# A change to a kernel

A Trainium2 kernel in Tile for eight cores. Each change is traced through the code before it is run; then its result is given, and at the end why.

## The inputs

From the reference program:

~~~python
D_MODEL = 2048
BATCH = 1
SEQ = 1024
DEPTH = 1
N_META = 16
D_ATTN = D_MODEL // 2
D_LRU = D_MODEL // 2
N_HEADS = 8
HEAD_DIM = D_ATTN // (2 * N_HEADS)
V_DIM = 2 * HEAD_DIM
N_LRU_BLOCKS = 8
LRU_BLOCK = D_LRU // N_LRU_BLOCKS
CONV_WIDTH = 4
LRU_C = 8.0
N_BUCKETS = 32
MAX_DISTANCE = 128
Q_BLOCK = 128
NORM_EPS = 1e-6
SUBLN_EPS = 1e-5
D_IN = 4 * D_ATTN + 2 * D_LRU
NEG_INF = -1e30
kernel_name = "hymba_diffattn_rglru_block"
_first_inputs = setup_float32
_narrow_inputs = setup_float32
~~~

The reference program's inputs, by name, type and shape, before any split over the cores:

~~~text
x: bfloat16 [1, 1024, 2048]
meta_tokens: bfloat16 [16, 2048]
rel_bias: bfloat16 [32, 8]
norm_g: bfloat16 [1, 2048]
w_in: bfloat16 [1, 2048, 6144]
conv_w: bfloat16 [1, 4, 1024]
conv_b: bfloat16 [1, 1024]
w_a: bfloat16 [1, 8, 128, 128]
b_a: bfloat16 [1, 1024]
w_x: bfloat16 [1, 8, 128, 128]
b_x: bfloat16 [1, 1024]
lru_lambda: bfloat16 [1, 1024]
lam_q1: bfloat16 [1, 64]
lam_k1: bfloat16 [1, 64]
lam_q2: bfloat16 [1, 64]
lam_k2: bfloat16 [1, 64]
subln_g: bfloat16 [1, 128]
w_out: bfloat16 [1, 2048, 2048]
final_g: bfloat16 [2048]
~~~

## The kernel

This version passes the check below.

~~~python
import math
import numpy as np
from concourse import mybir
import concourse.bass as bass
from concourse.masks import make_identity
BF = mybir.dt.bfloat16
F32 = mybir.dt.float32
ACT = mybir.ActivationFunctionType
ALU = mybir.AluOpType
AX = mybir.AxisListType
G = [list(range(8))]
W8 = ("core_a", "core_b", "hbm")
D = 2048
KT = 16
NM = 16
NT = 8
def input_shard_spec():
    return {
        "rel_bias": (None, W8),
        "conv_w": (None, None, W8),
        "conv_b": (None, W8),
        "b_a": (None, W8),
        "b_x": (None, W8),
        "lru_lambda": (None, W8),
        "w_a": (None, W8, None, None),
        "w_x": (None, W8, None, None),
        "w_out": (None, None, W8),
        "final_g": (W8,),
    }
def buckets():
    d = np.arange(128)
    big = 16 + (np.log(np.maximum(d, 1).astype(np.float32) / np.float32(16)) / np.float32(math.log(8.0)) * np.float32(16)).astype(np.int32)
    return np.where(d < 16, d, np.minimum(big, 31))
def kernel(tc, ins, outs):
    nc = tc.nc
    out = outs[0]
    x = ins["x"][0]
    from contextlib import ExitStack
    es = ExitStack()
    with es:
        cst = es.enter_context(tc.sbuf_pool(name="cst", bufs=1))
        wk = es.enter_context(tc.sbuf_pool(name="wk", bufs=2))
        ps = es.enter_context(tc.psum_pool(name="ps", bufs=4))
        att_all = [cst.tile([128, 8, 128], BF, name=f"att_all{j}") for j in range(NT)]
        CH = [(0, 2), (2, 5), (5, 8)]
        rec_all = [cst.tile([128, 8, (b - a) * 128], BF, name=f"rec_all{i}") for i, (a, b) in enumerate(CH)]
        z_all = [cst.tile([128, 8, 129], F32, name=f"z_all{j}") for j in range(NT)]
        cc = es.enter_context(tc.collective(replica_groups=G, shared_outs=[t[:] for t in att_all + rec_all + z_all], sems=19))
        sems = list(cc.sems)
        def allgather(dst, src):
            s = sems.pop()
            inc = cc.remote_dma_broadcast_einops(dst[:], src, remote_sem=s, repeat="R p f -> S p R f")
            cc.wait_inc(s, inc, acquire=[dst[:]])
        es.enter_context(tc.manual_schedule(engines={mybir.EngineType.PE, mybir.EngineType.SP, mybir.EngineType.Pool}))
        ident = cst.tile([128, 128], BF, name="ident")
        make_identity(nc, ident[:])
        identf = cst.tile([128, 128], F32, name="identf")
        make_identity(nc, identf[:])
        anti = cst.tile([128, 128], BF, name="anti")
        nc.gpsimd.memset(anti[:], 0.0)
        nc.gpsimd.affine_select(out=anti[:], in_=anti[:], compare_op=ALU.not_equal, fill=1.0, base=-127,
                                pattern=[[1, 128]], channel_multiplier=1)
        ones = cst.tile([128, 128], F32, name="ones")
        nc.vector.memset(ones[:], 1.0)
        mhalf = cst.tile([128, 1], F32, name="mhalf")
        nc.vector.memset(mhalf[:], -0.5)
        xts = {}
        def load_x(j):
            t = wk.tile([128, D], BF, name="xt", bufs=5)
            nc.sync.dma_start(out=t[:], in_=x[j * 128:(j + 1) * 128, :])
            xts[j] = t
        wt = cst.tile([128, KT, 6, 128], BF, name="wt")
        wv = ins["w_in"][0].rearrange("(k p) (s c) -> p k s c", p=128, s=6)
        def load_w(s):
            nc.sync.dma_start(out=wt[:, :, s, :], in_=wv[:, :, s, bass.ds(pid * 128, 128)])
        pr = cst.tile([24, 128], BF, name="pr")
        xm = wk.tile([128, D], BF, name="xt", bufs=5)
        lams = cst.tile([128, 4, 64], BF, name="lams")
        rb_row = cst.tile([1, 32], BF, name="rb_row")
        wa = cst.tile([128, 2, 128], BF, name="wa")
        nc.scalar.dma_start(out=xm[0:NM, :], in_=ins["meta_tokens"][:, :])
        nc.scalar.dma_start(out=pr[0:16, :], in_=ins["norm_g"][0].rearrange("(k p) -> k p", p=128))
        nc.scalar.dma_start(out=rb_row[:], in_=ins["rel_bias"][:, :].rearrange("a b -> b a"))
        load_x(0)
        load_x(1)
        pid = nc.sync.partition_id()
        load_w(1)
        load_w(0)
        load_x(2)
        load_x(3)
        load_x(4)
        load_w(2)
        load_w(3)
        load_w(4)
        load_w(5)
        nc.gpsimd.dma_start(out=pr[16:20, :], in_=ins["conv_w"][0])
        for i, n in enumerate(["conv_b", "b_a", "b_x", "lru_lambda"]):
            nc.gpsimd.dma_start(out=pr[20 + i:21 + i, :], in_=ins[n][:, :])
        nc.gpsimd.dma_start(out=wa[:, 0, :], in_=ins["w_a"][0, 0])
        nc.gpsimd.dma_start(out=wa[:, 1, :], in_=ins["w_x"][0, 0])
        sg_row = cst.tile([1, 128], BF, name="sg_row")
        nc.sync.dma_start(out=sg_row[:], in_=ins["subln_g"][:, :])
        for i, n in enumerate(["lam_q1", "lam_k1", "lam_q2", "lam_k2"]):
            nc.sync.dma_start(out=lams[:, i, :], in_=ins[n][0].partition_broadcast(128))
        rb = cst.tile([1, 32], F32, name="rb")
        nc.gpsimd.tensor_copy(rb[:], rb_row[:])
        nc.gpsimd.tensor_scalar(rb[:], rb[:], rb[:, 31:32], None, ALU.subtract)
        rtab = cst.tile([1, 367], BF, name="rtab")
        nc.gpsimd.memset(rtab[:], 0.0)
        nc.gpsimd.memset(rtab[:, 240:367], -1e30)
        bk = buckets()
        for bi in range(31):
            ds_ = np.nonzero(bk == bi)[0]
            lo, hi = 239 - int(ds_[-1]), 240 - int(ds_[0])
            nc.gpsimd.tensor_copy(rtab[:, lo:hi], rb[:, bi:bi + 1].to_broadcast([1, hi - lo]))
        bwin = cst.tile([128, 240], BF, name="bwin")
        rsrc = rtab[:]
        nc.gpsimd.dma_start(out=bwin[:], in_=bass.AP(rsrc.tensor, rsrc.offset, [[rsrc.ap[0][0], 1], [1, 128], [1, 240]]))
        prg = ps.tile([128, 16], BF, name="bk")
        nc.tensor.transpose(prg[:], pr[0:16, :], ident[0:16, 0:16])
        gcol = cst.tile([128, KT], F32, name="gcol")
        nc.vector.tensor_copy(gcol[:], prg[:])
        def fold_g(s, ns=1, eng=None):
            for k in range(KT):
                w_ = wt[:, k, s:s + ns, :]
                (eng or nc.vector).tensor_scalar(w_, w_, gcol[:, k:k + 1], None, ALU.mult)
        hT = cst.tile([128, KT, 1040], BF, name="hT")
        rs = cst.tile([128, NT + 1, 4], F32, name="rs")
        RB = cst.tile([128, 1040], F32, name="RB")
        junk = cst.tile([128, D // 2], BF, name="junk")
        def transp(src, n, col, early):
            for g in range(2):
                tp = ps.tile([128, 8, 128], BF, name="bk") if not early else ps.tile([128, 16, 128], BF, name="s", bufs=2)
                for i in range(8):
                    k = g * 8 + i
                    nc.tensor.transpose(tp[:, i, 0:n], src[0:n, k * 128:(k + 1) * 128], ident[0:n, 0:n])
                dst = hT[:, g * 8:(g + 1) * 8, col:col + n]
                if g == 0:
                    nc.scalar.copy(dst, tp[:, 0:8, 0:n])
                else:
                    nc.vector.tensor_copy(dst, tp[:, 0:8, 0:n])
        dgs = {}
        def stats(src, n, i):
            ss, r = rs[0:n, i, 0:1], rs[0:n, i, 1:2]
            for q in range(2):
                sc, acc = src[0:n, q * 1024:(q + 1) * 1024], rs[0:n, i, 2 + q:3 + q]
                nc.scalar.activation(junk[0:n, :], sc, ACT.Square, accum_out=acc)
            nc.vector.tensor_tensor(ss, rs[0:n, i, 2:3], rs[0:n, i, 3:4], ALU.add)
            nc.vector.tensor_scalar(ss, ss, 1.0 / D, 1e-6, ALU.mult, ALU.add)
            yield 2
            nc.gpsimd.tensor_tensor(r, ss, mhalf[0:n, :], ALU.pow)
            nc.vector.tensor_scalar(rs[0:n, i, 2:3], r, 0.5, None, ALU.mult)
            dg = wk.tile([128, 128], F32, name="dg", bufs=3)
            nc.vector.tensor_scalar(dg[0:n, 0:n], identf[0:n, 0:n], r, None, ALU.mult)
            dgs[i] = dg
        def rowb(n, i, col):
            dg = dgs[i]
            bp = ps.tile([128, n], F32, name="bk")
            nc.tensor.matmul(bp[:], lhsT=ones[0:n, :], rhs=dg[0:n, 0:n], start=True, stop=True)
            nc.scalar.copy(RB[:, col:col + n], bp[:])
        kT = cst.tile([128, 1040], BF, name="kT")
        qT = cst.tile([128, 1024], BF, name="qT")
        V = cst.tile([128, NT, 128], BF, name="V")
        Vm = cst.tile([NM, 128], BF, name="Vm")
        SG = cst.tile([128, NT, 128], BF, name="SG")
        uT = cst.tile([128, 3 + 1040], BF, name="uT")
        nc.vector.memset(uT[:, 0:3], 0.0)
        def proj_T(s, c0, n, evac, pre=None):
            p = ps.tile([128, n], F32, name="bk")
            for k in range(KT):
                nc.tensor.matmul(p[:], lhsT=wt[:, k, s, :], rhs=hT[:, k, c0:c0 + n], start=k == 0, stop=k == KT - 1)
                if k == 7:
                    yield
            if pre:
                pre()
            evac(p)
        def proj_vg(j):
            p = ps.tile([128, 256], F32, name="bk")
            for k in range(KT):
                nc.tensor.matmul(p[:], lhsT=hT[:, k, NM + j * 128:NM + (j + 1) * 128], rhs=wt[:, k, 2:4, :], start=k == 0, stop=k == KT - 1)
            nc.vector.tensor_scalar(V[:, j, :], p[:, 0:128], rs[:, j, 1:2], None, ALU.mult)
            tg = wk.tile([128, 128], F32, name="tg")
            nc.scalar.activation(tg[:], p[:, 128:256], ACT.Tanh, scale=rs[:, j, 2:3])
            nc.vector.scalar_tensor_tensor(SG[:, j, :], tg[:], 1.0, p[:, 128:256], ALU.add, ALU.mult)
        def proj_vmeta():
            p = ps.tile([NM, 128], F32, name="bk")
            for k in range(KT):
                nc.tensor.matmul(p[:], lhsT=hT[:, k, 0:NM], rhs=wt[:, k, 2, :], start=k == 0, stop=k == KT - 1)
            nc.vector.tensor_scalar(Vm[:], p[:], rs[0:NM, NT, 1:2], None, ALU.mult)
        hprev = [None]
        hs, gls = {}, {}
        def lru_a(ci):
            a0, b0 = CH[ci]
            s0 = 0 if ci == 0 else NM + a0 * 128
            s1 = NM + b0 * 128
            n = s1 - s0
            cv = wk.tile([128, 400], F32, name="cv", bufs=1)[:, 0:n]
            cvb = wk.tile([128, 400], BF, name="cvb")[:, 0:n]
            nc.scalar.activation(cv, uT[:, s0:s0 + n], ACT.Identity, scale=cw[0], bias=cb)
            nc.vector.scalar_tensor_tensor(cv, uT[:, s0 + 1:s0 + 1 + n], cw[1], cv, ALU.mult, ALU.add)
            nc.vector.scalar_tensor_tensor(cv, uT[:, s0 + 2:s0 + 2 + n], cw[2], cv, ALU.mult, ALU.add)
            nc.vector.scalar_tensor_tensor(cvb, uT[:, s0 + 3:s0 + 3 + n], cw[3], cv, ALU.mult, ALU.add)
            yield 2
            pa = ps.tile([128, n], F32, name="bk")
            nc.tensor.matmul(pa[:], lhsT=wa[:, 0, :], rhs=cvb, start=True, stop=True)
            px = ps.tile([128, n], F32, name="bk")
            nc.tensor.matmul(px[:], lhsT=wa[:, 1, :], rhs=cvb, start=True, stop=True)
            ta = wk.tile([128, 400], F32, name="ta", bufs=1)[:, 0:n]
            ti = wk.tile([128, 400], F32, name="ti", bufs=1)[:, 0:n]
            nc.scalar.activation(ta, pa[:], ACT.Tanh, scale=0.5, bias=hba)
            nc.scalar.activation(ti, px[:], ACT.Tanh, scale=0.5, bias=hbx)
            a = wk.tile([128, 400], F32, name="a", bufs=1)[:, 0:n]
            nc.scalar.activation(a, ta, ACT.Exp, scale=m4, bias=m4)
            nc.scalar.activation(ta, ta, ACT.Tanh, scale=p4, bias=p4)
            a2 = wk.tile([128, 400], F32, name="cv", bufs=1)[:, 0:n]
            nc.scalar.activation(a2, a, ACT.Square)
            nc.vector.scalar_tensor_tensor(a2, a2, 1.0, ta, ALU.add, ALU.mult)
            nc.scalar.activation(a2, a2, ACT.Sqrt)
            if ci == 0:
                nc.vector.memset(a2[:, 0:1], 1.0)
            nc.vector.scalar_tensor_tensor(ti, ti, 1.0, cvb, ALU.add, ALU.mult)
            nc.vector.scalar_tensor_tensor(ti, ti, 0.5, a2, ALU.mult, ALU.mult)
            h = wk.tile([128, 400], F32, name="hs", bufs=1)[:, 0:n]
            nc.vector.tensor_tensor_scan(h, a, ti, 0.0 if hprev[0] is None else hprev[0], ALU.mult, ALU.add)
            hl = wk.tile([128, 1], F32, name="hl")
            nc.vector.tensor_copy(hl[:], h[:, n - 1:n])
            hprev[0] = hl[:]
            yield 2
            while ci not in gls:
                yield 1
            gl = gls[ci]
            nr = (b0 - a0) * 128
            off = n - nr
            tg = wk.tile([128, 400], BF, name="tgl", bufs=1)[:, 0:nr]
            nc.scalar.activation(tg, gl, ACT.Tanh, scale=0.5)
            nc.vector.scalar_tensor_tensor(tg, tg, 1.0, gl, ALU.add, ALU.mult)
            rc = wk.tile([128, 384], BF, name="rc")[:, 0:nr]
            nc.vector.scalar_tensor_tensor(rc, h[:, off:off + nr], 0.5, tg, ALU.mult, ALU.mult)
            yield 2
            allgather(rec_all[ci], rc)
        def attention(j):
            L = 128 * (j + 1)
            N = L + NM
            split = N > 1024
            S, X = [], []
            for m in range(2):
                S.append(ps.tile([128, 1024], F32, name="s", bufs=2))
                X.append(ps.tile([128, NM], F32, name="bk") if split else None)
            segs = [([S[0][:, c:min(c + 512, N)], S[1][:, c:min(c + 512, N)]], c, min(512, N - c)) for c in range(0, min(N, 1024), 512)]
            if split:
                segs.append(([X[0][:], X[1][:]], 1024, NM))
            wc = max(0, 128 * j - 96)
            win = [(wc, N - wc, 240 - (N - wc))]
            for dst, c, w in segs:
                for m in range(2):
                    pr_ = slice(64 * m, 64 * m + 64)
                    hit = any(max(c, wc) < min(c + w, wc + ww) for wc, ww, _ in win)
                    nc.tensor.matmul(dst[m], lhsT=qT[pr_, j * 128:(j + 1) * 128], rhs=kT[pr_, c:c + w], start=True, stop=not hit)
            for wc, ww, b0 in win:
                for dst, c, w in segs:
                    lo, hi = max(c, wc), min(c + w, wc + ww)
                    if lo >= hi:
                        continue
                    for m in range(2):
                        nc.tensor.matmul(dst[m][:, lo - c:hi - c], lhsT=anti[:], rhs=bwin[:, b0 + lo - wc:b0 + hi - wc],
                                         start=False, stop=True)
            M = min(N, 1024)
            st = wk.tile([128, 16], F32, name="ast", bufs=4)
            E = []
            for m in range(2):
                nm = st[:, m:m + 1]
                nc.vector.reduce_max(nm, S[m][:, 0:M], axis=AX.X, negate=True)
                if split:
                    nc.vector.reduce_max(st[:, 4 + m:5 + m], X[m][:], axis=AX.X, negate=True)
                    nc.vector.tensor_tensor(nm, nm, st[:, 4 + m:5 + m], ALU.min)
                e = wk.tile([128, 1040], BF, name=f"e{m}")
                nc.scalar.activation(e[:, 0:M], S[m][:, 0:M], ACT.Exp, bias=nm, accum_out=st[:, 2 + m:3 + m])
                if split:
                    nc.scalar.activation(e[:, M:N], X[m][:], ACT.Exp, bias=nm, accum_out=st[:, 6 + m:7 + m])
                    nc.vector.tensor_tensor(st[:, 2 + m:3 + m], st[:, 2 + m:3 + m], st[:, 6 + m:7 + m], ALU.add)
                E.append(e)
            l1, l2 = st[:, 2:3], st[:, 3:4]
            nc.vector.reciprocal(st[:, 8:9], l2)
            nc.vector.scalar_tensor_tensor(st[:, 9:10], l1, nlam[:], st[:, 8:9], ALU.mult, ALU.mult)
            nc.vector.scalar_tensor_tensor(st[:, 10:11], l1, 1e-5, l1, ALU.mult, ALU.mult)
            P = E[0]
            nc.vector.tensor_scalar(E[1][:, 0:N], E[1][:, 0:N], st[:, 9:10], None, ALU.mult)
            nc.vector.tensor_tensor(P[:, 0:N], E[1][:, 0:N], E[0][:, 0:N], ALU.add)
            yield 4 if j < 4 else 5
            PT = wk.tile([128, NT, 128], BF, name="PT")
            PTm = wk.tile([NM, 128], BF, name="PTm")
            b = 0
            while b <= j:
                nb = min(4, j + 1 - b)
                tp = ps.tile([128, 4, 128], BF, name="bk")
                for i in range(nb):
                    nc.tensor.transpose(tp[:, i, :], P[:, NM + (b + i) * 128:NM + (b + i + 1) * 128], ident[:])
                if b == 0:
                    nc.scalar.copy(PT[:, b:b + nb, :], tp[:, 0:nb, :])
                else:
                    nc.vector.tensor_copy(PT[:, b:b + nb, :], tp[:, 0:nb, :])
                b += nb
            tp = ps.tile([NM, 128], BF, name="bk")
            nc.tensor.transpose(tp[:], P[:, 0:NM], ident[:])
            nc.vector.tensor_copy(PTm[:], tp[:])
            yield 2
            O = ps.tile([128, 128], F32, name="bk")
            for b in range(j + 1):
                nc.tensor.matmul(O[:], lhsT=PT[:, b, :], rhs=V[:, b, :], start=b == 0, stop=False)
            nc.tensor.matmul(O[:], lhsT=PTm[:], rhs=Vm[:], start=False, stop=True)
            sq = wk.tile([128, 128], BF, name="sq")
            nc.scalar.activation(sq[:], O[:], ACT.Square, accum_out=st[:, 11:12])
            nc.vector.scalar_tensor_tensor(st[:, 12:13], st[:, 11:12], 1.0 / 128, st[:, 10:11], ALU.mult, ALU.add)
            nc.gpsimd.tensor_tensor(st[:, 14:15], st[:, 12:13], mhalf[:], ALU.pow)
            nc.vector.tensor_tensor(st[:, 13:14], st[:, 14:15], rs[:, j, 1:2], ALU.mult)
            an = wk.tile([128, 128], BF, name="an")
            nc.vector.scalar_tensor_tensor(an[:], O[:], st[:, 13:14], SG[:, j, :], ALU.mult, ALU.mult)
            yield 3
            tp = ps.tile([128, 128], BF, name="bk")
            nc.tensor.transpose(tp[:], an[:], ident[:])
            at = wk.tile([128, 128], BF, name="at")
            nc.vector.tensor_scalar(at[:], tp[:], gsub[:], None, ALU.mult)
            yield 1
            allgather(att_all[j], at[:])
        wo = cst.tile([128, KT, 256], BF, name="wo")
        xs = cst.tile([128, NT, 256], BF, name="xs")
        fg = cst.tile([128, 256], BF, name="fg")
        def load_out():
            nc.sync.dma_start(out=wo[:], in_=ins["w_out"][0].rearrange("(k p) c -> p k c", p=128))
            nc.sync.dma_start(out=xs[:], in_=x.rearrange("(t p) d -> p t d", p=128)[:, :, bass.ds(pid * 256, 256)])
            nc.sync.dma_start(out=fg[:], in_=ins["final_g"][:].partition_broadcast(128))
        ops = {}
        def outproj(j):
            ci = [i for i, (a, b) in enumerate(CH) if a <= j < b][0]
            o = (j - CH[ci][0]) * 128
            p = ps.tile([128, 256], F32, name="bk")
            for r in range(8):
                nc.tensor.matmul(p[:], lhsT=rec_all[ci][:, r, o:o + 128], rhs=wo[:, 8 + r, :], start=r == 0, stop=False)
            for r in range(8):
                nc.tensor.matmul(p[:], lhsT=att_all[j][:, r, :], rhs=wo[:, r, :], start=False, stop=r == 7)
            ops[j] = p
        def outpost(j):
            p = ops[j]
            y = wk.tile([128, 256], F32, name="y")
            nc.vector.tensor_tensor(y[:], p[:], xs[:, j, :], ALU.add)
            z = wk.tile([128, 129], F32, name="z")
            sq = wk.tile([128, 256], BF, name="ysq", bufs=1)
            nc.scalar.activation(sq[:], y[:], ACT.Square, accum_out=z[:, 128:129])
            nc.vector.tensor_tensor(z[:, 0:128].bitcast(BF), y[:], fg[:], ALU.mult)
            allgather(z_all[j], z[:])
        def final(j):
            st = wk.tile([128, 2], F32, name="fst")
            zf = z_all[j][:]
            nc.vector.reduce_sum(st[:, 0:1], zf[:, :, 128], axis=AX.X)
            nc.vector.tensor_scalar(st[:, 0:1], st[:, 0:1], 1.0 / D, 1e-6, ALU.mult, ALU.add)
            nc.gpsimd.tensor_tensor(st[:, 1:2], st[:, 0:1], mhalf[:], ALU.pow)
            zz = z_all[j][:].bitcast(BF)[:, :, 0:256]
            nc.vector.tensor_scalar(zz, zz, st[:, 1:2], None, ALU.mult)
            nc.sync.dma_start(out=out[0, j * 128:(j + 1) * 128, :].rearrange("p (r c) -> p r c", r=8), in_=zz)
        secs = []
        def tick():
            for e in list(secs):
                e[1] -= 1
                if e[1] <= 0:
                    try:
                        e[1] = next(e[0]) or 1
                    except StopIteration:
                        secs.remove(e)
        def begin(gen, key):
            secs.append([gen, next(gen) or 1, key])
        def need(key):
            while any(e[2] == key for e in secs):
                tick()
        def unit(gen):
            for _ in gen:
                tick()
            tick()
        def cols(ci, meta):
            a, b = CH[ci]
            return (0 if ci == 0 and meta else NM + a * 128), NM + b * 128
        def X(j):
            if j not in xts:
                load_x(j)
            transp(xts[j], 128, NM + j * 128, j < 3)
            tick()
        def ST(j):
            begin(stats(xts[j], 128, j), ('s', j))
        def RBS(ci):
            for j in range(*CH[ci]):
                need(('s', j))
            if ci == 0:
                need(('s', NT))
                rowb(NM, NT, 0)
            for j in range(*CH[ci]):
                rowb(128, j, NM + j * 128)
        def U(ci):
            p0, p1 = cols(ci, True)
            unit(proj_T(4, p0, p1 - p0, lambda p: nc.vector.tensor_tensor(uT[:, 3 + p0:3 + p1], p[:], RB[:, p0:p1], ALU.mult)))
            begin(lru_a(ci), ('l', ci))
        def GL(ci):
            c0, c1 = cols(ci, False)
            gl = wk.tile([128, 384], BF, name="gl", bufs=1)[:, 0:c1 - c0]
            gls[ci] = gl
            unit(proj_T(5, c0, c1 - c0, lambda p: nc.vector.tensor_tensor(gl, p[:], RB[:, c0:c1], ALU.mult)))
        def K(ci):
            p0, p1 = cols(ci, True)
            unit(proj_T(1, p0, p1 - p0, lambda p: nc.vector.tensor_tensor(kT[:, p0:p1], p[:], RB[:, p0:p1], ALU.mult), lambda: RBS(ci)))
        def Q(ci):
            c0, c1 = cols(ci, False)
            unit(proj_T(0, c0, c1 - c0, lambda p: nc.vector.scalar_tensor_tensor(
                qT[:, c0 - NM:c1 - NM], p[:], 0.125, RB[:, c0:c1], ALU.mult, ALU.mult)))
        def VG(j):
            proj_vg(j)
            tick()
        def A(j):
            begin(attention(j), ('a', j))
        def opgen(j):
            yield 1
            outpost(j)
            yield 2
            final(j)
        def OP(j):
            need(('a', j))
            need(('l', [i for i, (a, b) in enumerate(CH) if a <= j < b][0]))
            outproj(j)
            begin(opgen(j), ('o', j))
            tick()
        transp(xm, NM, 0, True)
        begin(stats(xm, NM, NT), ('s', NT))
        X(0)
        X(1)
        ST(0)
        fold_g(0, 2)
        ST(1)
        K(0)
        X(2)
        Q(0)
        X(3)
        ST(2)
        X(4)
        ST(3)
        ST(4)
        prp = ps.tile([128, 24], BF, name="bk")
        nc.tensor.transpose(prp[:], pr[:], ident[0:24, 0:24])
        prm = cst.tile([128, 24], F32, name="prm")
        nc.vector.tensor_copy(prm[:], prp[:])
        cw = [prm[:, 16 + i:17 + i] for i in range(4)]
        cb = prm[:, 20:21]
        hb = cst.tile([128, 2], F32, name="hb")
        nc.vector.tensor_scalar(hb[:], prm[:, 21:23], 0.5, None, ALU.mult)
        hba, hbx = hb[:, 0:1], hb[:, 1:2]
        sp = cst.tile([128, 4], F32, name="sp")
        nl = prm[:, 23:24]
        nc.vector.scalar_tensor_tensor(sp[:, 0:1], nl, -1.0, nl, ALU.mult, ALU.max)
        nc.scalar.activation(sp[:, 1:2], sp[:, 0:1], ACT.Exp, scale=-1.0)
        nc.scalar.activation(sp[:, 2:3], sp[:, 1:2], ACT.Ln, bias=1.0)
        nc.vector.tensor_scalar(sp[:, 3:4], nl, -1.0, 0.0, ALU.mult, ALU.max)
        sp4 = cst.tile([128, 2], F32, name="sp4")
        nc.vector.scalar_tensor_tensor(sp4[:, 0:1], sp[:, 2:3], 1.0, sp[:, 3:4], ALU.mult, ALU.add)
        nc.vector.tensor_scalar(sp4[:, 1:2], sp4[:, 0:1], -4.0, None, ALU.mult)
        nc.vector.tensor_scalar(sp4[:, 0:1], sp4[:, 0:1], 4.0, None, ALU.mult)
        p4, m4 = sp4[:, 0:1], sp4[:, 1:2]
        fold_g(2, 2)
        K(1)
        Q(1)
        sgp = ps.tile([128, 1], BF, name="bk")
        nc.tensor.transpose(sgp[:], sg_row[:], ident[0:1, 0:1])
        gsub = cst.tile([128, 1], F32, name="gsub")
        nc.vector.tensor_scalar(gsub[:], sgp[:], 0.4, None, ALU.mult)
        lt = wk.tile([128, 2, 64], F32, name="cv", bufs=1)
        ls = cst.tile([128, 4], F32, name="ls")
        nlam = cst.tile([128, 1], F32, name="nlam")
        for i in range(2):
            nc.vector.tensor_tensor(lt[:, i, :], lams[:, 2 * i, :], lams[:, 2 * i + 1, :], ALU.mult)
        nc.vector.reduce_sum(ls[:, 0:2], lt[:], axis=AX.X)
        nc.scalar.activation(ls[:, 2:4], ls[:, 0:2], ACT.Exp)
        nc.vector.scalar_tensor_tensor(nlam[:], ls[:, 3:4], -0.2, ls[:, 2:3], ALU.add, ALU.subtract)
        proj_vmeta()
        VG(0)
        A(0)
        VG(1)
        load_x(5)
        load_x(6)
        load_x(7)
        load_out()
        VG(2)
        fold_g(4, 2)
        VG(3)
        A(1)
        VG(4)
        X(5)
        ST(5)
        A(2)
        X(6)
        ST(6)
        X(7)
        ST(7)
        K(2)
        Q(2)
        A(3)
        U(0)
        GL(0)
        A(4)
        VG(5)
        U(1)
        A(5)
        VG(6)
        GL(1)
        VG(7)
        A(6)
        U(2)
        GL(2)
        A(7)
        for j in range(8):
            OP(j)
        while secs:
            tick()
~~~

## The check

Each version is built for the chip and then run in the instruction-level simulator with its race detector on. The run must end, and the outputs must be finite and agree with the reference within bounds. A version can fail by a data race, a semaphore race, a deadlock, NaN or inf, wrong values, a read of memory that it has not written, or a refusal by the build. The simulator fills memory that was never written with NaN and refuses most reads of bytes that still belong to an earlier tile. Tile gives a tile its slot at its first write; tiles of one tag take their slots in the order in which the code first writes them, while other ready work may be reordered; a deadlock over slots is found when the kernel is built. The race detector takes semaphore waits and drains, with what follows from them, as order. Queue order serves between TensorE's matmuls and transposes, except in the row-tile case below; on another engine it does not order a compute instruction's write after an earlier compute instruction's read, whatever the distance. It also counts as data races, when nothing orders them, two engines on one PSUM bank and 32-partition quadrant, reads included; two matmuls from different row tiles of one tiling mode into one bank and quadrant; and two Pool instructions in which different Q7 cores both read or both write the same 16 partitions, the cores being counted from each operand's start partition. A wait on an engine's compute instruction covers its earlier compute instructions. Most reads of SBUF or PSUM bytes last written under another tensor's name are refused, padding included.

## Change 1, to the kernel above

~~~diff
--- before.py
+++ after.py
@@ -47,11 +47,18 @@
         z_all = [cst.tile([128, 8, 129], F32, name=f"z_all{j}") for j in range(NT)]
         cc = es.enter_context(tc.collective(replica_groups=G, shared_outs=[t[:] for t in att_all + rec_all + z_all], sems=19))
         sems = list(cc.sems)
+        clock = [0.0]
+        def mm(out, lhsT, rhs, start, stop):
+            clock[0] += max(0.07, rhs.shape[-1] * 0.000514)
+            nc.tensor.matmul(out, lhsT=lhsT, rhs=rhs, start=start, stop=stop)
+        def tr(out, in_, idn):
+            clock[0] += 0.08
+            nc.tensor.transpose(out, in_, idn)
         def allgather(dst, src):
             s = sems.pop()
             inc = cc.remote_dma_broadcast_einops(dst[:], src, remote_sem=s, repeat="R p f -> S p R f")
             cc.wait_inc(s, inc, acquire=[dst[:]])
-        es.enter_context(tc.manual_schedule(engines={mybir.EngineType.PE, mybir.EngineType.SP, mybir.EngineType.Pool}))
+        es.enter_context(tc.manual_schedule())
         ident = cst.tile([128, 128], BF, name="ident")
         make_identity(nc, ident[:])
         identf = cst.tile([128, 128], F32, name="identf")
@@ -117,7 +124,7 @@
         rsrc = rtab[:]
         nc.gpsimd.dma_start(out=bwin[:], in_=bass.AP(rsrc.tensor, rsrc.offset, [[rsrc.ap[0][0], 1], [1, 128], [1, 240]]))
         prg = ps.tile([128, 16], BF, name="bk")
-        nc.tensor.transpose(prg[:], pr[0:16, :], ident[0:16, 0:16])
+        tr(prg[:], pr[0:16, :], ident[0:16, 0:16])
         gcol = cst.tile([128, KT], F32, name="gcol")
         nc.vector.tensor_copy(gcol[:], prg[:])
         def fold_g(s, ns=1, eng=None):
@@ -133,7 +140,7 @@
                 tp = ps.tile([128, 8, 128], BF, name="bk") if not early else ps.tile([128, 16, 128], BF, name="s", bufs=2)
                 for i in range(8):
                     k = g * 8 + i
-                    nc.tensor.transpose(tp[:, i, 0:n], src[0:n, k * 128:(k + 1) * 128], ident[0:n, 0:n])
+                    tr(tp[:, i, 0:n], src[0:n, k * 128:(k + 1) * 128], ident[0:n, 0:n])
                 dst = hT[:, g * 8:(g + 1) * 8, col:col + n]
                 if g == 0:
                     nc.scalar.copy(dst, tp[:, 0:8, 0:n])
@@ -145,31 +152,31 @@
             for q in range(2):
                 sc, acc = src[0:n, q * 1024:(q + 1) * 1024], rs[0:n, i, 2 + q:3 + q]
                 nc.scalar.activation(junk[0:n, :], sc, ACT.Square, accum_out=acc)
+            yield 2.5
             nc.vector.tensor_tensor(ss, rs[0:n, i, 2:3], rs[0:n, i, 3:4], ALU.add)
             nc.vector.tensor_scalar(ss, ss, 1.0 / D, 1e-6, ALU.mult, ALU.add)
-            yield 2
+            yield 0.3
             nc.gpsimd.tensor_tensor(r, ss, mhalf[0:n, :], ALU.pow)
-            nc.vector.tensor_scalar(rs[0:n, i, 2:3], r, 0.5, None, ALU.mult)
+            yield 1.0
             dg = wk.tile([128, 128], F32, name="dg", bufs=3)
             nc.vector.tensor_scalar(dg[0:n, 0:n], identf[0:n, 0:n], r, None, ALU.mult)
             dgs[i] = dg
         def rowb(n, i, col):
             dg = dgs[i]
             bp = ps.tile([128, n], F32, name="bk")
-            nc.tensor.matmul(bp[:], lhsT=ones[0:n, :], rhs=dg[0:n, 0:n], start=True, stop=True)
+            mm(bp[:], lhsT=ones[0:n, :], rhs=dg[0:n, 0:n], start=True, stop=True)
             nc.scalar.copy(RB[:, col:col + n], bp[:])
         kT = cst.tile([128, 1040], BF, name="kT")
         qT = cst.tile([128, 1024], BF, name="qT")
-        V = cst.tile([128, NT, 128], BF, name="V")
+        VG2 = cst.tile([128, NT, 2, 128], BF, name="VG2")
         Vm = cst.tile([NM, 128], BF, name="Vm")
-        SG = cst.tile([128, NT, 128], BF, name="SG")
         uT = cst.tile([128, 3 + 1040], BF, name="uT")
         nc.vector.memset(uT[:, 0:3], 0.0)
-        def proj_T(s, c0, n, evac, pre=None):
+        def projT(s, c0, n, evac, pre=None):
             p = ps.tile([128, n], F32, name="bk")
             for k in range(KT):
-                nc.tensor.matmul(p[:], lhsT=wt[:, k, s, :], rhs=hT[:, k, c0:c0 + n], start=k == 0, stop=k == KT - 1)
-                if k == 7:
+                mm(p[:], lhsT=wt[:, k, s, :], rhs=hT[:, k, c0:c0 + n], start=k == 0, stop=k == KT - 1)
+                if k % 4 == 3 and k < KT - 1:
                     yield
             if pre:
                 pre()
@@ -177,15 +184,17 @@
         def proj_vg(j):
             p = ps.tile([128, 256], F32, name="bk")
             for k in range(KT):
-                nc.tensor.matmul(p[:], lhsT=hT[:, k, NM + j * 128:NM + (j + 1) * 128], rhs=wt[:, k, 2:4, :], start=k == 0, stop=k == KT - 1)
-            nc.vector.tensor_scalar(V[:, j, :], p[:, 0:128], rs[:, j, 1:2], None, ALU.mult)
-            tg = wk.tile([128, 128], F32, name="tg")
-            nc.scalar.activation(tg[:], p[:, 128:256], ACT.Tanh, scale=rs[:, j, 2:3])
-            nc.vector.scalar_tensor_tensor(SG[:, j, :], tg[:], 1.0, p[:, 128:256], ALU.add, ALU.mult)
+                mm(p[:], lhsT=hT[:, k, NM + j * 128:NM + (j + 1) * 128], rhs=wt[:, k, 2:4, :], start=k == 0, stop=k == KT - 1)
+                if k % 8 == 7 and k < KT - 1:
+                    yield
+            nc.vector.tensor_scalar(VG2[:, j, :, :], p[:], rs[:, j, 1:2], None, ALU.mult)
+            tg = wk.tile([128, 128], BF, name="tg")
+            nc.scalar.activation(tg[:], VG2[:, j, 1, :], ACT.Tanh, scale=0.5)
+            nc.vector.scalar_tensor_tensor(VG2[:, j, 1, :], tg[:], 1.0, VG2[:, j, 1, :], ALU.add, ALU.mult)
         def proj_vmeta():
             p = ps.tile([NM, 128], F32, name="bk")
             for k in range(KT):
-                nc.tensor.matmul(p[:], lhsT=hT[:, k, 0:NM], rhs=wt[:, k, 2, :], start=k == 0, stop=k == KT - 1)
+                mm(p[:], lhsT=hT[:, k, 0:NM], rhs=wt[:, k, 2, :], start=k == 0, stop=k == KT - 1)
             nc.vector.tensor_scalar(Vm[:], p[:], rs[0:NM, NT, 1:2], None, ALU.mult)
         hprev = [None]
         hs, gls = {}, {}
@@ -197,46 +206,53 @@
             cv = wk.tile([128, 400], F32, name="cv", bufs=1)[:, 0:n]
             cvb = wk.tile([128, 400], BF, name="cvb")[:, 0:n]
             nc.scalar.activation(cv, uT[:, s0:s0 + n], ACT.Identity, scale=cw[0], bias=cb)
+            yield 0.9
             nc.vector.scalar_tensor_tensor(cv, uT[:, s0 + 1:s0 + 1 + n], cw[1], cv, ALU.mult, ALU.add)
             nc.vector.scalar_tensor_tensor(cv, uT[:, s0 + 2:s0 + 2 + n], cw[2], cv, ALU.mult, ALU.add)
+            yield 1.2
             nc.vector.scalar_tensor_tensor(cvb, uT[:, s0 + 3:s0 + 3 + n], cw[3], cv, ALU.mult, ALU.add)
-            yield 2
+            yield 0.8
             pa = ps.tile([128, n], F32, name="bk")
-            nc.tensor.matmul(pa[:], lhsT=wa[:, 0, :], rhs=cvb, start=True, stop=True)
+            mm(pa[:], lhsT=wa[:, 0, :], rhs=cvb, start=True, stop=True)
             px = ps.tile([128, n], F32, name="bk")
-            nc.tensor.matmul(px[:], lhsT=wa[:, 1, :], rhs=cvb, start=True, stop=True)
+            mm(px[:], lhsT=wa[:, 1, :], rhs=cvb, start=True, stop=True)
+            yield 0.4
             ta = wk.tile([128, 400], F32, name="ta", bufs=1)[:, 0:n]
             ti = wk.tile([128, 400], F32, name="ti", bufs=1)[:, 0:n]
             nc.scalar.activation(ta, pa[:], ACT.Tanh, scale=0.5, bias=hba)
             nc.scalar.activation(ti, px[:], ACT.Tanh, scale=0.5, bias=hbx)
+            yield 1.0
             a = wk.tile([128, 400], F32, name="a", bufs=1)[:, 0:n]
             nc.scalar.activation(a, ta, ACT.Exp, scale=m4, bias=m4)
             nc.scalar.activation(ta, ta, ACT.Tanh, scale=p4, bias=p4)
-            a2 = wk.tile([128, 400], F32, name="cv", bufs=1)[:, 0:n]
-            nc.scalar.activation(a2, a, ACT.Square)
-            nc.vector.scalar_tensor_tensor(a2, a2, 1.0, ta, ALU.add, ALU.mult)
-            nc.scalar.activation(a2, a2, ACT.Sqrt)
-            if ci == 0:
-                nc.vector.memset(a2[:, 0:1], 1.0)
             nc.vector.scalar_tensor_tensor(ti, ti, 1.0, cvb, ALU.add, ALU.mult)
-            nc.vector.scalar_tensor_tensor(ti, ti, 0.5, a2, ALU.mult, ALU.mult)
-            h = wk.tile([128, 400], F32, name="hs", bufs=1)[:, 0:n]
-            nc.vector.tensor_tensor_scan(h, a, ti, 0.0 if hprev[0] is None else hprev[0], ALU.mult, ALU.add)
-            hl = wk.tile([128, 1], F32, name="hl")
-            nc.vector.tensor_copy(hl[:], h[:, n - 1:n])
-            hprev[0] = hl[:]
-            yield 2
+            yield 1.0
             while ci not in gls:
-                yield 1
+                yield 0.5
             gl = gls[ci]
             nr = (b0 - a0) * 128
             off = n - nr
             tg = wk.tile([128, 400], BF, name="tgl", bufs=1)[:, 0:nr]
             nc.scalar.activation(tg, gl, ACT.Tanh, scale=0.5)
+            a2 = wk.tile([128, 400], F32, name="cv", bufs=1)[:, 0:n]
+            nc.vector.tensor_tensor(a2, a, a, ALU.mult)
+            nc.vector.scalar_tensor_tensor(a2, a2, 1.0, ta, ALU.add, ALU.mult)
+            yield 1.2
+            nc.scalar.activation(a2, a2, ACT.Sqrt)
             nc.vector.scalar_tensor_tensor(tg, tg, 1.0, gl, ALU.add, ALU.mult)
+            yield 2.0
+            if ci == 0:
+                nc.vector.memset(a2[:, 0:1], 1.0)
+            nc.vector.scalar_tensor_tensor(ti, ti, 0.5, a2, ALU.mult, ALU.mult)
+            h = wk.tile([128, 400], F32, name="hs", bufs=1)[:, 0:n]
+            nc.vector.tensor_tensor_scan(h, a, ti, 0.0 if hprev[0] is None else hprev[0], ALU.mult, ALU.add)
+            yield 1.0
+            hl = wk.tile([128, 1], F32, name="hl")
+            nc.vector.tensor_copy(hl[:], h[:, n - 1:n])
+            hprev[0] = hl[:]
             rc = wk.tile([128, 384], BF, name="rc")[:, 0:nr]
             nc.vector.scalar_tensor_tensor(rc, h[:, off:off + nr], 0.5, tg, ALU.mult, ALU.mult)
-            yield 2
+            yield 0.9
             allgather(rec_all[ci], rc)
         def attention(j):
             L = 128 * (j + 1)
@@ -255,38 +271,46 @@
                 for m in range(2):
                     pr_ = slice(64 * m, 64 * m + 64)
                     hit = any(max(c, wc) < min(c + w, wc + ww) for wc, ww, _ in win)
-                    nc.tensor.matmul(dst[m], lhsT=qT[pr_, j * 128:(j + 1) * 128], rhs=kT[pr_, c:c + w], start=True, stop=not hit)
+                    mm(dst[m], lhsT=qT[pr_, j * 128:(j + 1) * 128], rhs=kT[pr_, c:c + w], start=True, stop=not hit)
             for wc, ww, b0 in win:
                 for dst, c, w in segs:
                     lo, hi = max(c, wc), min(c + w, wc + ww)
                     if lo >= hi:
                         continue
                     for m in range(2):
-                        nc.tensor.matmul(dst[m][:, lo - c:hi - c], lhsT=anti[:], rhs=bwin[:, b0 + lo - wc:b0 + hi - wc],
+                        mm(dst[m][:, lo - c:hi - c], lhsT=anti[:], rhs=bwin[:, b0 + lo - wc:b0 + hi - wc],
                                          start=False, stop=True)
+            yield 0.3
             M = min(N, 1024)
+            f = N / 1040
             st = wk.tile([128, 16], F32, name="ast", bufs=4)
-            E = []
+            E = [wk.tile([128, 1040], BF, name=f"e{m}") for m in range(2)]
             for m in range(2):
                 nm = st[:, m:m + 1]
                 nc.vector.reduce_max(nm, S[m][:, 0:M], axis=AX.X, negate=True)
                 if split:
                     nc.vector.reduce_max(st[:, 4 + m:5 + m], X[m][:], axis=AX.X, negate=True)
                     nc.vector.tensor_tensor(nm, nm, st[:, 4 + m:5 + m], ALU.min)
-                e = wk.tile([128, 1040], BF, name=f"e{m}")
+                if m == 0:
+                    yield 0.2 + 1.1 * f
+            for m in range(2):
+                nm = st[:, m:m + 1]
+                e = E[m]
                 nc.scalar.activation(e[:, 0:M], S[m][:, 0:M], ACT.Exp, bias=nm, accum_out=st[:, 2 + m:3 + m])
                 if split:
                     nc.scalar.activation(e[:, M:N], X[m][:], ACT.Exp, bias=nm, accum_out=st[:, 6 + m:7 + m])
+            yield 0.9 + 2.2 * f
+            if split:
+                for m in range(2):
                     nc.vector.tensor_tensor(st[:, 2 + m:3 + m], st[:, 2 + m:3 + m], st[:, 6 + m:7 + m], ALU.add)
-                E.append(e)
             l1, l2 = st[:, 2:3], st[:, 3:4]
             nc.vector.reciprocal(st[:, 8:9], l2)
             nc.vector.scalar_tensor_tensor(st[:, 9:10], l1, nlam[:], st[:, 8:9], ALU.mult, ALU.mult)
-            nc.vector.scalar_tensor_tensor(st[:, 10:11], l1, 1e-5, l1, ALU.mult, ALU.mult)
             P = E[0]
             nc.vector.tensor_scalar(E[1][:, 0:N], E[1][:, 0:N], st[:, 9:10], None, ALU.mult)
             nc.vector.tensor_tensor(P[:, 0:N], E[1][:, 0:N], E[0][:, 0:N], ALU.add)
-            yield 4 if j < 4 else 5
+            nc.vector.scalar_tensor_tensor(st[:, 10:11], l1, 1e-5, l1, ALU.mult, ALU.mult)
+            yield 0.9 + 1.0 * f
             PT = wk.tile([128, NT, 128], BF, name="PT")
             PTm = wk.tile([NM, 128], BF, name="PTm")
             b = 0
@@ -294,33 +318,36 @@
                 nb = min(4, j + 1 - b)
                 tp = ps.tile([128, 4, 128], BF, name="bk")
                 for i in range(nb):
-                    nc.tensor.transpose(tp[:, i, :], P[:, NM + (b + i) * 128:NM + (b + i + 1) * 128], ident[:])
+                    tr(tp[:, i, :], P[:, NM + (b + i) * 128:NM + (b + i + 1) * 128], ident[:])
                 if b == 0:
                     nc.scalar.copy(PT[:, b:b + nb, :], tp[:, 0:nb, :])
                 else:
                     nc.vector.tensor_copy(PT[:, b:b + nb, :], tp[:, 0:nb, :])
                 b += nb
             tp = ps.tile([NM, 128], BF, name="bk")
-            nc.tensor.transpose(tp[:], P[:, 0:NM], ident[:])
+            tr(tp[:], P[:, 0:NM], ident[:])
             nc.vector.tensor_copy(PTm[:], tp[:])
-            yield 2
+            yield 1.0
             O = ps.tile([128, 128], F32, name="bk")
             for b in range(j + 1):
-                nc.tensor.matmul(O[:], lhsT=PT[:, b, :], rhs=V[:, b, :], start=b == 0, stop=False)
-            nc.tensor.matmul(O[:], lhsT=PTm[:], rhs=Vm[:], start=False, stop=True)
+                mm(O[:], lhsT=PT[:, b, :], rhs=VG2[:, b, 0, :], start=b == 0, stop=False)
+            mm(O[:], lhsT=PTm[:], rhs=Vm[:], start=False, stop=True)
+            yield 0.3
             sq = wk.tile([128, 128], BF, name="sq")
             nc.scalar.activation(sq[:], O[:], ACT.Square, accum_out=st[:, 11:12])
+            yield 0.6
             nc.vector.scalar_tensor_tensor(st[:, 12:13], st[:, 11:12], 1.0 / 128, st[:, 10:11], ALU.mult, ALU.add)
-            nc.gpsimd.tensor_tensor(st[:, 14:15], st[:, 12:13], mhalf[:], ALU.pow)
-            nc.vector.tensor_tensor(st[:, 13:14], st[:, 14:15], rs[:, j, 1:2], ALU.mult)
+            nc.gpsimd.tensor_tensor(st[:, 13:14], st[:, 12:13], mhalf[:], ALU.pow)
+            yield 1.2
             an = wk.tile([128, 128], BF, name="an")
-            nc.vector.scalar_tensor_tensor(an[:], O[:], st[:, 13:14], SG[:, j, :], ALU.mult, ALU.mult)
-            yield 3
+            nc.vector.scalar_tensor_tensor(an[:], O[:], st[:, 13:14], VG2[:, j, 1, :], ALU.mult, ALU.mult)
+            yield 0.7
             tp = ps.tile([128, 128], BF, name="bk")
-            nc.tensor.transpose(tp[:], an[:], ident[:])
+            tr(tp[:], an[:], ident[:])
+            yield 0.4
             at = wk.tile([128, 128], BF, name="at")
             nc.vector.tensor_scalar(at[:], tp[:], gsub[:], None, ALU.mult)
-            yield 1
+            yield 0.5
             allgather(att_all[j], at[:])
         wo = cst.tile([128, KT, 256], BF, name="wo")
         xs = cst.tile([128, NT, 256], BF, name="xs")
@@ -335,9 +362,9 @@
             o = (j - CH[ci][0]) * 128
             p = ps.tile([128, 256], F32, name="bk")
             for r in range(8):
-                nc.tensor.matmul(p[:], lhsT=rec_all[ci][:, r, o:o + 128], rhs=wo[:, 8 + r, :], start=r == 0, stop=False)
+                mm(p[:], lhsT=rec_all[ci][:, r, o:o + 128], rhs=wo[:, 8 + r, :], start=r == 0, stop=False)
             for r in range(8):
-                nc.tensor.matmul(p[:], lhsT=att_all[j][:, r, :], rhs=wo[:, r, :], start=False, stop=r == 7)
+                mm(p[:], lhsT=att_all[j][:, r, :], rhs=wo[:, r, :], start=False, stop=r == 7)
             ops[j] = p
         def outpost(j):
             p = ops[j]
@@ -347,6 +374,7 @@
             sq = wk.tile([128, 256], BF, name="ysq", bufs=1)
             nc.scalar.activation(sq[:], y[:], ACT.Square, accum_out=z[:, 128:129])
             nc.vector.tensor_tensor(z[:, 0:128].bitcast(BF), y[:], fg[:], ALU.mult)
+            yield 1.2
             allgather(z_all[j], z[:])
         def final(j):
             st = wk.tile([128, 2], F32, name="fst")
@@ -354,23 +382,27 @@
             nc.vector.reduce_sum(st[:, 0:1], zf[:, :, 128], axis=AX.X)
             nc.vector.tensor_scalar(st[:, 0:1], st[:, 0:1], 1.0 / D, 1e-6, ALU.mult, ALU.add)
             nc.gpsimd.tensor_tensor(st[:, 1:2], st[:, 0:1], mhalf[:], ALU.pow)
+            yield 1.0
             zz = z_all[j][:].bitcast(BF)[:, :, 0:256]
             nc.vector.tensor_scalar(zz, zz, st[:, 1:2], None, ALU.mult)
             nc.sync.dma_start(out=out[0, j * 128:(j + 1) * 128, :].rearrange("p (r c) -> p r c", r=8), in_=zz)
         secs = []
         def tick():
             for e in list(secs):
-                e[1] -= 1
-                if e[1] <= 0:
+                while e[1] <= clock[0]:
                     try:
-                        e[1] = next(e[0]) or 1
+                        e[1] = clock[0] + next(e[0])
                     except StopIteration:
                         secs.remove(e)
+                        break
+        def skip():
+            clock[0] = max(clock[0], min(e[1] for e in secs))
+            tick()
         def begin(gen, key):
-            secs.append([gen, next(gen) or 1, key])
+            secs.append([gen, clock[0] + next(gen), key])
         def need(key):
             while any(e[2] == key for e in secs):
-                tick()
+                skip()
         def unit(gen):
             for _ in gen:
                 tick()
@@ -395,30 +427,29 @@
                 rowb(128, j, NM + j * 128)
         def U(ci):
             p0, p1 = cols(ci, True)
-            unit(proj_T(4, p0, p1 - p0, lambda p: nc.vector.tensor_tensor(uT[:, 3 + p0:3 + p1], p[:], RB[:, p0:p1], ALU.mult)))
+            unit(projT(4, p0, p1 - p0, lambda p: nc.vector.tensor_tensor(uT[:, 3 + p0:3 + p1], p[:], RB[:, p0:p1], ALU.mult)))
             begin(lru_a(ci), ('l', ci))
         def GL(ci):
             c0, c1 = cols(ci, False)
             gl = wk.tile([128, 384], BF, name="gl", bufs=1)[:, 0:c1 - c0]
             gls[ci] = gl
-            unit(proj_T(5, c0, c1 - c0, lambda p: nc.vector.tensor_tensor(gl, p[:], RB[:, c0:c1], ALU.mult)))
+            unit(projT(5, c0, c1 - c0, lambda p: nc.vector.tensor_tensor(gl, p[:], RB[:, c0:c1], ALU.mult)))
         def K(ci):
             p0, p1 = cols(ci, True)
-            unit(proj_T(1, p0, p1 - p0, lambda p: nc.vector.tensor_tensor(kT[:, p0:p1], p[:], RB[:, p0:p1], ALU.mult), lambda: RBS(ci)))
+            unit(projT(1, p0, p1 - p0, lambda p: nc.vector.tensor_tensor(kT[:, p0:p1], p[:], RB[:, p0:p1], ALU.mult), lambda: RBS(ci)))
         def Q(ci):
             c0, c1 = cols(ci, False)
-            unit(proj_T(0, c0, c1 - c0, lambda p: nc.vector.scalar_tensor_tensor(
+            unit(projT(0, c0, c1 - c0, lambda p: nc.vector.scalar_tensor_tensor(
                 qT[:, c0 - NM:c1 - NM], p[:], 0.125, RB[:, c0:c1], ALU.mult, ALU.mult)))
         def VG(j):
-            proj_vg(j)
-            tick()
+            unit(proj_vg(j))
         def A(j):
             begin(attention(j), ('a', j))
         def opgen(j):
-            yield 1
-            outpost(j)
-            yield 2
-            final(j)
+            yield 0.3
+            yield from outpost(j)
+            yield 3.5
+            yield from final(j)
         def OP(j):
             need(('a', j))
             need(('l', [i for i, (a, b) in enumerate(CH) if a <= j < b][0]))
@@ -441,7 +472,7 @@
         ST(3)
         ST(4)
         prp = ps.tile([128, 24], BF, name="bk")
-        nc.tensor.transpose(prp[:], pr[:], ident[0:24, 0:24])
+        tr(prp[:], pr[:], ident[0:24, 0:24])
         prm = cst.tile([128, 24], F32, name="prm")
         nc.vector.tensor_copy(prm[:], prp[:])
         cw = [prm[:, 16 + i:17 + i] for i in range(4)]
@@ -464,7 +495,7 @@
         K(1)
         Q(1)
         sgp = ps.tile([128, 1], BF, name="bk")
-        nc.tensor.transpose(sgp[:], sg_row[:], ident[0:1, 0:1])
+        tr(sgp[:], sg_row[:], ident[0:1, 0:1])
         gsub = cst.tile([128, 1], F32, name="gsub")
         nc.vector.tensor_scalar(gsub[:], sgp[:], 0.4, None, ALU.mult)
         lt = wk.tile([128, 2, 64], F32, name="cv", bufs=1)
@@ -514,4 +545,4 @@
         for j in range(8):
             OP(j)
         while secs:
-            tick()
+            skip()
~~~

### Trace

1. The diff, hunk by hunk.
 - `clock`, `mm`, `tr`: a modelled clock that advances with each matmul or transpose.
 - `tc.manual_schedule()`: the engine set is dropped, so the code's order now fixes ACT and DVE too, not only PE, SP and Pool.
 - `stats`: new yields; the `rs[...,2:3]` half scale is removed.
 - `V` and `SG` merge into `VG2` [128,8,2,128]; `proj_vg` becomes a generator; `tg` becomes BF.
 - `projT` yields three times, holding one "bk" bank.
 - `lru_a`: more yields; `a2` (tag "cv", bufs=1) is now written after the wait for `gls[ci]`.
 - `attention`: yields in model time; `st[:,13:14]` comes straight from the pow; `O` and the last `tp` are held over yields.
 - `outpost` and `final` are generators; `tick`, `skip`, `begin` and `need` run on the clock.

2. Arithmetic of `VG2`. The gate was `(tanh(0.5*r*g)+1)*g`, later scaled by `r`. Now `VG2[:, j, :, :]` holds `r*p`, tanh uses scale 0.5, and `an` uses `st[:,13:14]` without `rs`. It is the same product, with one more bf16 rounding. The writer precedes each reader: every `A(j)` follows `VG(j)`, except that `A(5)` to `A(7)` must also be looked at: VG(5) precedes A(5), VG(7) precedes A(6) and A(7). Closed. The removed `rs[...,2:3]` half has no reader left.

3. Semaphores. There are 8 att, 3 rec and 8 z gathers, 19 pops against `sems=19`. The order of emission is the same on every core, since the clock depends on shapes only. Closed.

4. Generators. `opgen` uses `yield from` on both halves. `skip` takes `min` over `secs`, non-empty in both loops that call it. `lru_a` yields 0.5 while waiting, so the clock moves. Closed.

5. Early phase. `dg` has 3 slots: NT,0,1 are read by `RBS(0)`, then 2,3,4 by `RBS(1)`, then 5,6,7 by `RBS(2)`. K(0) holds `p` and rowb tiles, each copied out at once. Closed.

6. Question: do "bufs=1" tags of `lru_a` interleave between chunks, now that ACT and DVE are fixed in code order? The clock must be run by hand. Take t=0 just after A(0) begins.
 - VG ticks each 8*0.1316=1.05. A(0) reaches its O at 6.62 after VG(3). A(1) is begun at 7.14, VG(4) ends at about 9.25, X(5) ticks at 10.53, A(2) is begun at 11.19.
 - X(6) ticks at 12.47, X(7) at 13.83. K(2) (0.79 per four matmuls) waits in `RBS(2)` for stats 7 and ends near 19.25. Q(2) ends near 22.5. A(3) begins at about 23.53.
 - U(0): 16*0.14=2.24 plus one A(2) transpose, end 25.85. `begin(lru_a(0))` writes `cv` and yields 0.9, due 26.75.

7. From there, with A(3) and A(4) as the other generators:
 - GL(0) ticks at 26.37, 26.90, 27.43, 27.95. At 26.90 lru 0 does two DVE steps and is due 28.10. `gl` is evacuated near 27.95, before lru 0 looks at it.
 - A(4) adds 0.96, to 28.91. VG(5) ticks at 29.97: A(3) transposes (0.40), lru 0 writes `cvb` at 30.37, due 31.17.
 - VG(5) ends at 31.42: A(3)'s O (0.35), then `pa` and `px` (0.28), lru 0 due 32.17.
 - U(1) ticks at 32.84 (ta, ti; due 33.84), 33.63, and 34.42 (`a`, second `ta`, `ti`; `yield 1.0`, due 35.42). U(1) ends at 35.21.
 - PSUM here: O of A(3), `pa`, `px` and U(1)'s `p` make four "bk" slots, and `pa`/`px` are read at 32.84 before another is asked for. That does not block.

8. At 35.21 `begin(lru_a(1), ...)` runs at once the line `nc.scalar.activation(cv, uT[:, s0:s0 + n], ACT.Identity, scale=cw[0], bias=cb)`. This is the second chunk's "cv", bufs=1. Chunk 0's first `cv` has had its last reader, so chunk 1 gets the single slot. Chunk 0 has not yet written its `a2`, which shares the tag: `a2 = wk.tile([128, 400], F32, name="cv", bufs=1)` stands after the 35.42 resume.

9. The next tick comes in VG(6), after A(5)'s 1.05 and 1.05 more, near 37.3. Both are due (lru 0 at 35.42, lru 1 at 36.11). `for e in list(secs)` visits lru 0 first, as it was begun first. It finds `0 in gls` and emits `nc.vector.tensor_tensor(a2, a, a, ALU.mult)` on DVE. That first write needs the "cv" slot held by chunk 1. The slot is freed only after `nc.vector.scalar_tensor_tensor(cvb, ..., cw[3], cv, ...)` of chunk 1, emitted later on the same DVE. DVE is held in code order, so the `a2` write waits for an instruction behind it. That is a cycle over a slot.

10. Is the finding a matter of rounding in the clock? Chunk 0 must finish reading `a2` before U(1) ends. Its yields up to that read sum to 0.9+1.2+0.8+0.4+1.0+1.0+1.2+2.0=8.5, before any waiting for ticks, and U(1) ends 9.4 after the start. The `a2` read comes after two more delays totalling 3.2 past the 35.42 resume, so an error of a few tenths does not save it. If chunk 0 had written `a2` just before 35.21, chunk 1's `cv` write on ACT would sit ahead of chunk 0's `nc.scalar.activation(a2, a2, ACT.Sqrt)` on ACT, while needing `a2` released: a cycle again. In the kernel before the change ACT and DVE were not pinned, and one uninterrupted step of `lru_a` held the whole life of `a2`.

11. Remaining places, briefly. `gls[ci] = gl` is set before the evacuation, so chunk 1 could in principle read `gl` early in GL(1); with tick quantisation it is a possible second fault only. `e0`/`e1` (bufs=2) are spaced by gaps of several units. `z` has its gather after the yield, with two slots. None is met before the slot cycle, which is found when the kernel is built.

12. Weighing: the "cv" cycle is fixed by the emitted order, independent of run-time timing, and comes before any simulation. The forecast is a deadlock over the single "cv" slot between chunk 0's `a2` and chunk 1's `cv`.

Verdict before the run: it deadlocks (chance of passing: 6 in 100).

### Result

The version deadlocked.

~~~text
concourse.bass_interp.DeadlockException: Deadlock detected!
Tile cv_1141 (needed by I-1142, InstTensorTensor from kernel.py::238) is waiting for a slot of tag 'cv' (without tag= or offset=, a tile's tag is its name) of pool 'wk' (bufs=1); all of that tag's slots are held by cv_1117.
Tile bk_1178 (needed by I-1179, InstMatmult from kernel.py::53) is waiting for a slot of tag 'bk' (without tag= or offset=, a tile's tag is its name) of pool 'ps' (bufs=4); all of that tag's slots are held by bk_1128, bk_1137, bk_1152, bk_1155.
If the tiles on a line above must be live at the same time, raise bufs= for their tag or give some of them another tag.
Core 0, ins I-1143, InstTensorScalarPtr from kernel.py::239 deadlocked waiting for instruction I-1142, InstTensorTensor from kernel.py::238 to complete in instruction I-1143
Core 0, ins I-1154, InstTensorCopy from kernel.py::325 deadlocked waiting for instruction I-1143, InstTensorScalarPtr from kernel.py::239 to start in instruction I-1154
Core 0, ins I-1157, InstTensorCopy from kernel.py::329 deadlocked waiting for instruction I-1154, InstTensorCopy from kernel.py::325 to start in instruction I-1157
Core 0, ins I-1158, InstTensorScalarPtr from kernel.py::210 deadlocked waiting for instruction I-1157, InstTensorCopy from kernel.py::329 to start in instruction I-1158
Core 0, ins I-1159, InstTensorScalarPtr from kernel.py::211 deadlocked waiting for instruction I-1158, InstTensorScalarPtr from kernel.py::210 to complete in instruction I-1159
Core 0, ins I-1163, InstTensorReduce from kernel.py::290 deadlocked waiting for instruction I-1159, InstTensorScalarPtr from kernel.py::211 to start in instruction I-1163
Core 0, ins I-1172, InstTensorScalarPtr from kernel.py::190 deadlocked waiting for instruction I-1163, InstTensorReduce from kernel.py::290 to start in instruction I-1172
[cut]
~~~

## Trying a fix

Steps 8 and 9 found it: cv_1117 is chunk 1's cv, and cv_1141 is chunk 0's a2, whose first write is I-1142 at line 238. bk_1178 waits behind the stuck engines. Chunks must take turns on the single slots; step 11's early gls entry is mended too.

~~~diff
--- before.py
+++ after.py
@@ -429,10 +429,11 @@
             p0, p1 = cols(ci, True)
             unit(projT(4, p0, p1 - p0, lambda p: nc.vector.tensor_tensor(uT[:, 3 + p0:3 + p1], p[:], RB[:, p0:p1], ALU.mult)))
+            need(('l', ci - 1))
             begin(lru_a(ci), ('l', ci))
         def GL(ci):
             c0, c1 = cols(ci, False)
             gl = wk.tile([128, 384], BF, name="gl", bufs=1)[:, 0:c1 - c0]
+            unit(projT(5, c0, c1 - c0, lambda p: nc.vector.tensor_tensor(gl, p[:], RB[:, c0:c1], ALU.mult)))
             gls[ci] = gl
-            unit(projT(5, c0, c1 - c0, lambda p: nc.vector.tensor_tensor(gl, p[:], RB[:, c0:c1], ALU.mult)))
         def K(ci):
             p0, p1 = cols(ci, True)
@@ -542,4 +543,5 @@
         U(2)
         GL(2)
+        need(('l', 2))
         A(7)
         for j in range(8):
~~~

Chunk 0 now ends before chunk 1 writes cv, so cv, ta, ti, a, hs, tgl and gl never overlap. GL(ci - 1) always precedes U(ci), so need ends. The wait before A(7) keeps pa and px away from its two X tiles, the projection's p and A(6)'s O, five or more against four bk slots. By hand count bk peaks at four afterwards. No memory is added. Races or another PSUM overlap in the newly pinned order remain the risk. Chance of passing: 77 in 100.

The patched version passed the check.

The pass confirms that running one chunk at a time ends the slot cycle; the patched version was not run on a chip. The patch cures the fault, but gives up the overlap of `lru_a` chunks and of chunk 2 with `A(7)`. The later `gls[ci]` and `need(('l', 2))` were not tested alone, so they are not proven needed. "By hand count bk peaks at four" has no printed count, and no run measured it.

## Why change 1 failed

The rule is that a tile's first write waits until the last use of the tile holding its only slot. Where that use is emitted later on the same engine, held in code order by `tc.manual_schedule()`, neither can go first. Before the change VectorE and ScalarE were not in the engine set, and the use of `cv`, and later of `a2`, each fell within one step between yields.

On a chip. The build stops while the instructions are being ordered, so no program exists and nothing reaches a chip.

The trace in hindsight. The forecast was right, and steps 8 and 9 decided it. Step 10's sum recounts to 8.5, but its 9.4 rests on a false figure in step 6.

Step 6 is false in "8*0.1316=1.05". The `rhs` of `proj_vg` is `wt[:, k, 2:4, :]`, whose `shape[-1]` is 128, so `mm` adds 0.07 for each matmul and 0.56 for eight. The times in steps 6 to 10 that count a VG tick are therefore off, and `U(1)` ends about 8.4 after chunk 0 starts. Chunk 0 has still not written its `a2` by then, so the order in steps 8 and 9 stands, as the message shows.

Step 2 is false in "with one more bf16 rounding": there are two, the gate stored in `VG2` before the tanh, and `tg`, now BF.

Step 11's first doubt, `gls[ci] = gl` set before the evacuation, stays open: the message does not reach it. The patched version sets it after `unit(...)`, so its pass does not tell whether the earlier place would have failed.

To carry over. When generators are split by more yields and their engines are put in code order, list for each tag whose slots can all be held at once, `bufs=1` tags first, the emitted writes and last reads of every generator that can be alive together. A first write that waits, directly or through another ordered engine, for a read emitted later on its own ordered engine is a slot cycle.
